# A change to a kernel

A Trainium2 kernel in raw Bass. Each change is traced through the code before it is run; then its result is given, and at the end why.

## The inputs

From the reference program:

~~~python
D_MODEL = 2048
BATCH = 1
SEQ = 256
DEPTH = 1
DEC_BATCH = 8
DEC_SEQ = 1
PAST_LEN = 2048
PAGE_SIZE = 128
S5_WIDTH = D_MODEL // 2
S5_GROUP = 16
S5_GROUPS = S5_WIDTH // S5_GROUP
S5_STATE = 64
HG_WIDTH = D_MODEL // 2
HG_HEAD_DIM = 128
HG_HEADS = HG_WIDTH // HG_HEAD_DIM
HG_CHUNK = 64
SPLIT_SIZES = (S5_WIDTH, HG_WIDTH, HG_WIDTH, HG_WIDTH, HG_WIDTH, D_MODEL, D_MODEL)
IN_COLS = sum(SPLIT_SIZES)
SPLIT_POINTS = tuple(np.cumsum(SPLIT_SIZES)[:-1].tolist())
N_GROUPS = 4
EXPERTS_PER_GROUP = 8
N_EXPERTS = N_GROUPS * EXPERTS_PER_GROUP
TOP_K = 2
D_EXPERT = 256
PLE_DIM = 256
DEEPNORM_ALPHA = (2 * DEPTH) ** 0.25
DEEPNORM_BETA = (8 * DEPTH) ** -0.25
LN_EPS = 1e-5
RMS_EPS = 1e-6
DT_MIN = 1e-3
DT_MAX = 1e-1
kernel_name = "s5_hgrn2_gated_parallel_hiermoe_decoder_step"
F32 = jnp.float32
~~~

The reference program's inputs, by name, type and shape:

~~~text
x_prompt: float32 [1, 256, 2048]
x_sample: float32 [8, 1, 2048]
p_prompt: float32 [1, 1, 256, 256]
p_sample: float32 [1, 8, 1, 256]
state_s5_re: float32 [1, 8, 64, 64]
state_s5_im: float32 [1, 8, 64, 64]
state_hgrn: float32 [1, 8, 8, 128, 128]
w_in: float32 [1, 2048, 9216]
s5_lambda_re: float32 [1, 64, 64]
s5_lambda_im: float32 [1, 64, 64]
s5_log_dt: float32 [1, 64]
s5_b_re: float32 [1, 64, 64, 16]
s5_b_im: float32 [1, 64, 64, 16]
s5_c_re: float32 [1, 64, 16, 64]
s5_c_im: float32 [1, 64, 16, 64]
s5_d: float32 [1, 1024]
s5_w_glu: float32 [1, 1024, 1024]
hg_lower_bounds: float32 [1, 1024]
hg_norm_gain: float32 [1, 128]
w_branch_a: float32 [1, 1024, 2048]
w_branch_b: float32 [1, 1024, 2048]
w_out: float32 [1, 2048, 2048]
ln1_gain: float32 [1, 2048]
ln1_bias: float32 [1, 2048]
w_group_router: float32 [1, 2048, 4]
b_group_router: float32 [1, 4]
w_expert_router: float32 [1, 2048, 32]
b_expert_router: float32 [1, 32]
w_exp_gate: float32 [1, 32, 2048, 256]
w_exp_up: float32 [1, 32, 2048, 256]
w_exp_down: float32 [1, 32, 256, 2048]
w_ple_proj: float32 [1, 256, 2048]
w_ple_gate: float32 [1, 2048, 2048]
ln2_gain: float32 [1, 2048]
ln2_bias: float32 [1, 2048]
~~~

## The kernel

This version passes the check below. Parts that the changes do not touch are left out, as marked.

~~~python
from contextlib import ExitStack
import numpy as np
import concourse.bass as bass
from concourse import mybir
F32 = mybir.dt.float32
F32R = mybir.dt.float32r
I32 = mybir.dt.int32
U32 = mybir.dt.uint32
ALU = mybir.AluOpType
ACT = mybir.ActivationFunctionType
AX_X = mybir.AxisListType.X
P = 128
D = 2048
KD = D // P
T = 256
NB = 8
NT = T + NB
HALF = 128
W = 1024
KW = W // P
NST = 32
HEADS = 8
HG = 4
GROUPS, EPG, FE = 4, 8, 256
NEXP = GROUPS * EPG
RM = 10
FILLERS = (40, 12)
FIXED = 8
# ... lines 29 to 67 left out
N_IN, N_GLU, N_BB, N_BA, N_O, N_END = 0, 72, 76, 84, 92, 108
SPLIT_IN = 8
def is_split(n):
    return n < 4 * SPLIT_IN or n >= N_GLU
def split_count(n):
    return n if n <= 4 * SPLIT_IN else (4 * SPLIT_IN if n <= N_GLU else n - N_GLU + 4 * SPLIT_IN)
def build(nc, t, outs):
    base = (nc.sbuf_base + 63) // 64 * 64
    end = nc.sbuf_usable_end
    R_CONST = base
    R_XT = R_CONST + 17920
    R_Z = R_XT + KD * NT * 4
    ZSZ = KW * NT * 4
    R_GAB = R_Z + 5 * ZSZ
    R_RAW = R_GAB + 2 * KD * NT * 4
    R_HI = R_RAW + RD * 8192
    R_AR = R_HI + RH * 8192
    assert R_AR + 59520 <= end
    used_const = [R_CONST]
    def at(name, off, shape, dt=F32):
        return nc.alloc_sbuf_tensor_at(name, shape, dt, offset=off)
    def const(name, shape, dt=F32):
        size = 4
        for s in shape[1:]:
            size *= s
        off = used_const[0]
        used_const[0] = off + (size + 31) // 32 * 32
        assert used_const[0] <= R_XT, name
# ... lines 96 to 101 left out
    maskJ, maskC, maskB = small[:, 0:4], small[:, 4:6], small[:, 6:8]
# ... lines 103 to 107 left out
    dskip = const("dskip", [P, KW])
    gnorm = const("gnorm", [P, 1])
    lbraw = const("lbraw", [P, KW])
    lb = const("lb", [P, KW])
    oml = const("oml", [P, KW])
# ... lines 113 to 115 left out
    fin = const("fin", [P, 2, NST])
    finT_at = used_const[0]
    finT = const("finT", [NST, 2, 128])
    ab = const("ab", [P, 2, NST])
    mag = const("mag", [P, NST])
# ... lines 121 to 124 left out
    XT = at("XT", R_XT, [P, KD, NT])
    U = at("U", R_Z, [P, KW, NT])
    Q = at("Q", R_Z + ZSZ, [P, KW, NT])
    FG = at("FG", R_Z + 2 * ZSZ, [P, KW, NT])
    IV = at("IV", R_Z + 3 * ZSZ, [P, KW, NT])
    G = at("G", R_Z + 4 * ZSZ, [P, KW, NT])
    GA = at("GA", R_GAB, [P, KD, NT])
    GB = at("GB", R_GAB + KD * NT * 4, [P, KD, NT])
    XH = at("XH", R_GAB, [P, KD, NT], F32R)
    XL = at("XL", R_GAB + KD * NT * 4, [P, KD, NT], F32R)
# ... lines 135 to 137 left out
    xtok = at("xtok", R_AR, [P, 3, D])
    Pr = at("Pr", R_AR, [P, NST, HALF])
    Pi = at("Pi", R_AR + 16384, [P, NST, HALF])
    BBT = at("BBT", R_AR + 32768, [P, 2, KW, 128])
    CT = at("CT", R_AR + 40960, [P, 2, KW, 128])
    wA = at("wA", R_AR + 49152, [P, 2, T])
    wB = at("wB", R_AR + 51200, [P, 2, T])
    ws = at("ws", R_AR + 53248, [P, 2, T])
    xst = at("xst", R_AR + 55296, [P, 2, 2, T])
    o = R_Z + 3 * ZSZ
    braw = at("braw", o, [P, 2, NST, 16])
    craw = at("craw", o + 4096, [P, 2, KW, 64])
    o = R_Z + 4 * ZSZ
    yblk = at("yblk", o, [P, 2, NST, 32])
# ... lines 152 to 157 stand in the diff
    o = R_AR + 49152
    parnat = at("parnat", o, [NST, 3, 128])
    snat = at("snat", o + 1536, [P, 2, 2, 128])
    dtn = at("dtn", o + 3584, [NST, 2])
    sT = at("sT", o + 3616, [P, 2, 256])
    ublk = at("ublk", o + 5664, [P, KW, 4, NB])
    st1 = at("st1", o + 6688, [P, 256])
    st2 = at("st2", o + 7712, [P, 256])
    assert o + 8736 <= R_AR + 59392
    PP = at("PP", R_AR, [P, HG, T])
    SS = at("SS", R_AR + 4096, [P, HG, T])
    kt = at("kt", R_AR + 8192, [P, 2, HG, T])
    qt = at("qt", R_AR + 16384, [P, 2, HG, T])
# ... lines 171 to 174 left out
    S0 = at("S0", R_AR + 41088, [P, HG, 128])
    stS = at("stS", R_AR + 43136, [P, 2, NB, 128])
    sktok = at("sktok", R_AR + 51328, [NB, HG * 128])
# ... lines 178 to 188 stand in the diff
    YBL = at("YBL", R_AR + 5 * ZSZ, [P, KW, NT], F32R)
    MH = at("MH", R_Z + ZSZ, [P, KD, NT], F32R)
    ML = at("ML", R_Z + 3 * ZSZ, [P, KD, NT], F32R)
    htok = at("htok", R_AR, [P, 3, D])
    wrr = at("wrr", R_AR + 40960, [P, KD, 36])
# ... lines 194 to 196 left out
    HT = at("HT", R_XT, [P, KD, NT])
    plebuf = at("plebuf", sigtmp_at, [P, 4, NT])
    atok = at("atok", R_Z, [P, 3, D])
    hH = at("hH", R_AR + 24576, [P, 2, KD, 128], F32R)
    hL = at("hL", R_AR, [P, 2, KD, 128], F32R)
    hS = at("hS", R_AR + 52384, [P, KD, 128], F32R)
    assert R_AR + 52384 + 8192 <= end
# ... lines 204 to 208 left out
    Xg = at("Xg", R_Z + 24576, [P, KD, 256])
# ... lines 210 to 215 left out
    ln2 = at("ln2", R_Z + 24576, [P, 2, D])
    ln2row = at("ln2row", finT_at, [16, 256])
    ynorm = at("ynorm", R_GAB, [P, 3, D])
    logT = at("logT", R_Z + 40960, [36, NT])
    wrb = at("wrb", R_AR + 43264, [P, KD, 36])
    lnrow = at("lnrow", R_AR + 45568, [KD, 2, 128])
# ... lines 222 to 259 left out
    ln1 = const("ln1", [P, 2, KD])
    lnk = const("lnk", [P, 2, KD])
# ... lines 262 to 267 left out
    flag = const("flag", [P, 1], I32)
    order = const("order", [P, NEXP], I32)
    with ExitStack() as ctx:
        def sem(name):
# ... lines 272 to 278 stand in the diff
        m_land = [sem(f"expert_chunk_landed{n}") for n in range(RM)]
        hi_done, lo_done, chunk_used = sem("high_done"), sem("low_done"), sem("chunk_used")
        acc_ready = sem("tile_summed")
        acc_read = [sem(f"bank{m}_read") for m in range(4)]
# ... lines 283 to 287 left out
        a_hi, a_lo, a_raw = sem("act_high"), sem("act_low"), sem("act_raw")
# ... lines 289 to 296 left out
        yt_ready, gelu_done = sem("y_ready"), sem("gelu_done")
        outT, st_out = sem("states_transposed"), sem("stores_done")
# ... lines 299 to 303 left out
        h_fin, h_done = sem("hg_final"), sem("hg_done")
# ... lines 305 to 325 left out
        def chunk(n):
# ... lines 327 to 329 left out
            if n < N_GLU:
                return view(t["w_in"], n % 4, n // 4, 4, 512)
            if n < N_BB:
                return view(t["s5_w_glu"], (n - N_GLU) % 2, (n - N_GLU) // 2, 4, 512)
            if n < N_BA:
                return view(t["w_branch_b"], (n - N_BB) % 2, (n - N_BB) // 2, 4, 512)
            if n < N_O:
                return view(t["w_branch_a"], (n - N_BA) % 2, (n - N_BA) // 2, 4, 512)
            return view(t["w_out"], (n - N_O) % 4, (n - N_O) // 4, 4, 512)
        def ahead_of(n):
# ... lines 340 to 346 stand in the diff
        steps = [0, 1, 1.75, 2.5, 3.25, 4, 4.75, 5.25, 5.75, 6.25, 6.75, 7.5, 8.25, 9, 9.75, 10.5]
        hg_quarter = {}
        for hg in range(2):
            for p, at_ in enumerate(steps):
# ... lines 351 to 400 left out
        def by_feature(x):
            return x.rearrange("p (k f) -> p f k", k=KD)
# ... lines 403 to 405 left out
        def summed(eng, blk, m):
# ... lines 407 to 409 left out
            for b0, n0, kqs in ((BLK_O, N_O, 4), (BLK_BA, N_BA, 2), (BLK_BB, N_BB, 2),
                                (BLK_GLU, N_GLU, 2), (BLK_IN, N_IN, 4)):
                if blk >= b0:
                    eng.wait_ge(chunk_used, n0 + kqs * (blk - b0 + 1))
# ... lines 414 to 416 left out
        def _(pe):
# ... lines 418 to 429 left out
                return nc.tensor.matmul(out, w, x, start=start, stop=stop)
            def mm3(out, wh, wl, xh, xl, start, stop):
                mm(out, wh, xh, start, False)
                mm(out, wh, xl, False, False)
                return mm(out, wl, xh, False, stop)
# ... lines 435 to 441 stand in the diff
                                               ident[0:tn, 0:tn])
                last.then_inc(misc_ready, 1)
            def dense_chunk(n, blk, nk, kq, last_kq, xh, xl, xraw, slot, hslot, ahead=None):
                for m in range(4):
# ... lines 446 to 449 left out
                    for k in range(nk):
                        cols = slice(k * 512 + m * 128, k * 512 + (m + 1) * 128)
                        first, stop = kq == 0 and k == 0, last_kq and k == nk - 1
                        kx = kq * nk + k
                        if xh is None:
                            ins = mm(bank[m][:, 0:NT], raw[:, slot, cols], xraw[:, kx], first, stop)
                        else:
                            ins = mm3(bank[m][:, 0:NT], hi[:, hslot, cols], lo[:, slot, cols],
                                      xh[:, kx], xl[:, kx], first, stop)
                    if last_kq and m < 3:
                        ins.then_inc(acc_ready, 1)
                ins.then_inc(chunk_used, 1)
            def s5_b(tau):
                k, j = divmod(tau, 4)
                rows = slice(32 * j, 32 * j + 32)
                if tau >= 2:
                    pe.wait_ge(bu_read, tau - 1)
                for ri in range(2):
                    last = mm(bank[4 + tau % 2][:, ri * T:(ri + 1) * T], BBT[rows, ri, k, :],
                              U[rows, k, 0:T], True, True)
                last.then_inc(bu_ready, 1)
            ybank = {}
            def s5_c(tau):
                k, j = divmod(tau, 4)
# ... lines 474 to 476 left out
                pe.wait_ge(xt_ready, tau + 1)
# ... lines 478 to 486 left out
            def hgrn(hg, p):
# ... lines 488 to 502 left out
                if p <= 7:
                    if p:
                        pe.wait_ge(h_q, 7 * hg + p)
                    else:
                        pe.wait_ge(bu_read, NST)
                    for hp in range(2):
# ... lines 509 to 511 left out
                        for q in range(4):
                            hh, c = 2 * hp + q // 2, q % 2
                            cs = slice(c * 128, (c + 1) * 128)
# ... lines 515 to 570 left out
            for c in range(N_GLU):
# ... lines 572 to 619 left out
                if c == S5_END:
                    s5_c(NST - 2)
                    s5_c(NST - 1)
                    pe.wait_ge(yt_ready, KW)
# ... lines 624 to 645 left out
            def dense(n0, n1, blk0, kqs, xh, xl, after=None, parts=(0, 0)):
                for n in range(n0, n1):
                    kq, blk = (n - n0) % kqs, blk0 + (n - n0) // kqs
                    if n - n0 < parts[1]:
                        pe.wait_ge(a_lo, parts[0] + kq)
# ... lines 651 to 658 left out
            pe.wait_ge(a_lo, 3)
# ... lines 660 to 685 left out
            def to_tokens(name, src, ready):
                def go(j):
                    pe.wait_ge(ready, j + 1)
# ... lines 689 to 707 left out
            def fixed_counts():
                b = side("fixed")
                pe.wait_ge(oh_ready, 2)
                for tt, (t0, tn) in enumerate(TOK):
                    cs = slice(tt * FIXED, (tt + 1) * FIXED)
# ... lines 713 to 718 left out
            def counts():
                b = side("rank")
                pe.wait_ge(oh_ready, 3)
                for tt, (t0, tn) in enumerate(TOK):
                    cs = slice(tt * NEXP, (tt + 1) * NEXP)
# ... lines 724 to 738 left out
            def ple_gate(cb, kq):
                c = m_at["pg", cb, kq]
                m_landed(pe, c)
                if cb == 0 and kq == 0:
                    pe.wait_ge(ht_done, KD)
# ... lines 744 to 962 left out
        def _(sp):
            cc = t["consts"]
            def small_inputs():
# ... lines 966 to 979 left out
                sp.dma_start(small[:, :], cc[:, C_MJ:C_MJ + 24]).then_inc(s_const, 16)
                sp.dma_start(rowsel[:, :, :], cc[0:HG, C_RS:C_RS + 512].rearrange("p (h n) -> p h n", h=HG)).then_inc(
                    s_const, 16)
# ... lines 983 to 990 stand in the diff
                    s_x[i], 16)
            sp.dma_start(dtn[:, :], t["s5_log_dt"][0].rearrange("(t g) -> t g", g=2)).then_inc(s_par, 16)
            for i, n in enumerate(("s5_lambda_re", "s5_lambda_im")):
                sp.dma_start(parnat[:, i, :], t[n][0].rearrange("(t g) n -> t (g n)", g=2)).then_inc(s_par, 16)
            for n in range(N_END):
                if n == 3:
                    small_inputs()
                if n >= RD:
                    sp.wait_ge(chunk_used, n - RD + 1)
# ... lines 1000 to 1002 left out
            def slot_free(c):
                if c >= RM:
                    sp.wait_ge(m_used, c - RM + 1)
                elif c < 4:
                    sp.wait_ge(a_lo, 9)
                elif c < 8:
                    sp.wait_ge(chunk_used, N_END - RD + c - 4 + 1)
                else:
                    sp.wait_ge(chunk_used, N_END - RH + c - 8 + 1)
# ... lines 1012 to 1061 left out
            def store_rows(again):
                for tt, (t0, tn) in enumerate(TOK):
                    dst = outs[0][0, t0:t0 + tn, :] if tt < 2 else outs[1].rearrange("b a d -> (b a) d")
                    for half in range(2 if tt < 2 else 1):
                        cs = slice(1024 * half, 1024 * (half + 1)) if tt < 2 else slice(0, D)
                        sp.wait_ge(f_out, 6 * again + (2 * tt + half + 1 if tt < 2 else 6))
                        sp.dma_start(dst[:, cs], ynorm[0:tn, tt, cs]).then_inc(y_out, 16)
# ... lines 1069 to 1079 left out
        def _(pool):
            def state_view(x, h):
                return x[0, :, h].rearrange("b k v -> k b v")
            for k in range(KD):
                side_read(pool, ("x", k))
                nc.gpsimd.tensor_tensor(XL[:, k, :], XT[:, k, :], XH[:, k, :].bitcast(F32),
                                        ALU.subtract).then_inc(xt_done, 1)
            pool.wait_ge(trig_done, 3)
            for n, w in enumerate(LEVELS[:-1]):
                cr = Pr[:, :, w - 1:w].to_broadcast([P, NST, w])
                ci = Pi[:, :, w - 1:w].to_broadcast([P, NST, w])
                for i, (dst, x, y, op) in enumerate(((Pr, cr, ci, ALU.subtract), (Pi, ci, cr, ALU.add))):
                    tmp = ptmp[:, :, 0:w]
                    new = dst[:, :, w:2 * w]
                    nc.gpsimd.tensor_tensor(tmp, Pr[:, :, 0:w], x, ALU.mult).then_inc(tab_part, 1)
                    nc.gpsimd.tensor_tensor(new, Pi[:, :, 0:w], y, ALU.mult).then_inc(tab_part, 1)
                    pool.wait_ge(tab_part, 4 * n + 2 * i + 2)
                    nc.gpsimd.tensor_tensor(new, tmp, new, op).then_inc(tab_done, 2)
                    pool.wait_ge(tab_done, 4 * n + 2 * i + 2)
            pool.wait_ge(outT, 1)
            for ri in range(2):
                pool.dma_start(outs[2 + ri].rearrange("a b (t g) n -> (a b t) (g n)", g=2),
                               finT[:, ri, :]).then_inc(st_out, 16)
            pool.wait_ge(outT, 2)
            for ri in range(2):
                pool.dma_start(outs[5 + ri][0].rearrange("(r b) (t g) n -> (b t) r (g n)", r=2, g=2),
                               xs[:, ri, :].rearrange("p (r n) -> p r n", r=2)).then_inc(st_out, 16)
            pool.wait_ge(xt_used, NST)
            for h in range(2):
                pool.dma_start(stS[:, h % 2], state_view(t["state_hgrn"], h)).then_inc(h_stq[h % 2], 16)
            for h in range(HEADS):
# ... lines 1111 to 1114 left out
                    pool.wait_ge(misc_ready, misc[("o", hg, hh)][0] + 1)
                    pool.wait_ge(h_sto[h % 2], 16 * (h // 2 + 1))
                    pool.dma_start(stS[:, h % 2], state_view(t["state_hgrn"], h + 2)).then_inc(h_stq[h % 2], 16)
                if hh == HG - 1:
# ... lines 1119 to 1125 stand in the diff
            pool.wait_ge(chunk_used, N_BA)
            with nc.allow_non_contiguous_dma(reason="router columns, a feature on each partition"):
                pool.dma_start(wrr[:, :, 0:4], t["w_group_router"][0].rearrange("(k p) g -> p k g", p=P)).then_inc(
                    r_ld, 16)
# ... lines 1130 to 1136 left out
            pool.wait_ge(st_out, 16 * 4)
            for i, n in enumerate(("ln2_gain", "ln2_bias")):
                pool.dma_start(ln2row[8 * i:8 * i + 8, :], t[n][0].rearrange("(r n) -> r n", r=8)).then_inc(ln2_ld, 16)
            pool.wait_ge(chunk_used, N_END)
# ... lines 1141 to 1146 left out
            pool.wait_ge(st_out, 16 * 6)
# ... lines 1148 to 1150 left out
        def _(act):
# ... lines 1152 to 1155 left out
            for k in range(KD):
                b, read = side(("x", k))
                nc.scalar.activation(XH[:, k, :], b[:, 0:NT], ACT.Copy).then_inc(xh_done, 1)
                if k == 7:
                    act.wait_ge(landed[0], 16)
                    nc.scalar.activation(hi[:, 0, :], raw[:, 0, :], ACT.Copy).then_inc(hi_done, 1)
            act.wait_ge(s_par, 48)
            nc.scalar.activation(dtn[:, :], dtn[:, :], ACT.Exp).then_inc(dt_exp, 1)
            def high(n):
                s = split_count(n)
                act.wait_ge(landed[n % RD], 16 * (n // RD + 1))
                if s >= RH:
                    prev = n - RH if n - RH >= N_GLU or n < N_GLU else 4 * SPLIT_IN - RH + (n - N_GLU)
                    act.wait_ge(chunk_used, prev + 1)
                nc.scalar.activation(hi[:, s % RH, :], raw[:, n % RD, :], ACT.Copy).then_inc(hi_done, 1)
            def hgrn(hg, p):
                if p == 0:
                    for n, name in enumerate((("v", hg, 0), ("v", hg, 1), ("sv", hg), ("sk", hg))):
                        b, read = side(name)
                        if n < 2:
                            nc.scalar.activation(vtok[:, n].rearrange("p h v -> p (h v)"), b[:, :],
                                                 ACT.Copy).then_inc(read, 1)
                        else:
                            nc.scalar.activation((svtok, sktok)[n - 2][:, :], b[0:NB, :], ACT.Copy).then_inc(
                                read, 1)
                if p == 8:
                    for c in range(2):
                        b, read = side(("k", hg, c))
                        nc.scalar.activation(ktok[:, c].rearrange("p h v -> p (h v)"), b[:, :],
                                             ACT.Copy).then_inc(read, 1)
                if p == 9:
                    b, read = side(("S", hg, 0))
                    nc.scalar.activation(S0[:, :, :].rearrange("p h v -> p (h v)"), b[:, :],
                                         ACT.Copy).then_inc(read, 1)
                if 11 <= p <= 14:
                    hh = p - 11
                    b, read = side(("o", hg, hh))
                    nc.scalar.activation(O4[:, hh, :], b[:, 0:NT], ACT.Copy)
                    nc.scalar.activation(sq[:, hh, :], b[:, 0:NT], ACT.Square).then_inc(read, 1)
# ... lines 1195 to 1200 stand in the diff
                    high(c + 1)
                if c == 1:
                    act.wait_ge(ang_ready, 1)
# ... lines 1204 to 1207 left out
                if c == 2:
                    act.wait_ge(ang_ready, 2)
                    nc.scalar.activation(Pi[:, :, 0], par[:, 4], ACT.Sin).then_inc(trig_done, 1)
                    nc.scalar.activation(Pr[:, :, 0], par[:, 5], ACT.Sin).then_inc(trig_done, 1)
                if c == 5 or c == 6:
                    for ri in range(2):
                        for half in range(2):
                            b, read = side((c, ri, half))
                            dst = (BBT, CT)[c - 5][:, ri, half * 4:half * 4 + 4, :].rearrange("p k n -> p (k n)")
                            nc.scalar.activation(dst, b[:, :], ACT.Copy,
                                                 scale=-1.0 if c == 6 and ri else 1.0).then_inc(read, 1)
                if c == 7:
                    b, read = side("s")
                    nc.scalar.activation(sT[:, :, :].rearrange("p r n -> p (r n)"), b[:, :], ACT.Copy).then_inc(
                        read, 1)
                if c == S5_END + 1:
                    act.wait_ge(yt_ready, KW)
# ... lines 1225 to 1230 stand in the diff
                        summed(act, blk, m)
                        src = bank[m][:, 0:NT]
                        z, j = J // KW, J % KW
                        if z in (1, 4):
                            n = (z == 4) * KW + j
# ... lines 1236 to 1240 left out
                        if z == 5 and j == 0:
                            act.wait_ge(chunk_used, 4 * SPLIT_IN)
                        dst = (U, Q, FG, IV, G)[z][:, j] if z < 5 else (
# ... lines 1244 to 1257 stand in the diff
                    high(ahead)
                if N_GLU < n <= N_BB and n % 2 == 0:
                    js = slice(4 * ((n - N_GLU) // 2 - 1), 4 * ((n - N_GLU) // 2))
                    bulk(YAH[:, js, :], U[:, js, :], (a_raw, (n - N_GLU) // 2))
                if N_BA < n <= N_O and n % 2 == 0:
                    js = slice(4 * ((n - N_BA) // 2 - 1), 4 * ((n - N_BA) // 2))
                    bulk(MH[:, js, :], GA[:, js, :], (a_raw, 2 + (n - N_BA) // 2))
                if n < N_BB and n % 2 == 1:
                    blk, b0 = (n - N_GLU) // 2, BLK_GLU
                    for m in range(4):
                        summed(act, BLK_GLU + blk, m)
                        k = 2 * KW + 4 * blk + m
# ... lines 1270 to 1272 left out
                if n == N_O:
                    for k in range(2):
                        b, read = side(f"p{k}")
                        nc.scalar.activation(pT[:, k, :], b[:, 0:NT], ACT.Copy).then_inc(read, 1)
                def to_htok(j):
                    for tt, (t0, tn) in enumerate(TOK):
                        b, read = side(("h", j, tt))
                        act.wait_ge(stat_done, 3 * j + tt + 1)
                        nc.scalar.activation(by_feature(htok[0:tn, tt, :])[:, 32 * j:32 * j + 32, :],
                                             b[0:tn, :].rearrange("p (f k) -> p f k", k=KD),
                                             ACT.Copy).then_inc(read, 1)
# ... lines 1284 to 1288 left out
                if n == N_END - 1:
                    to_htok(3)
                    act.wait_ge(logT_done, 1)
                    nc.scalar.activation(logT[:, :], bank[7][0:36, 0:NT], ACT.Copy).then_inc(logT_read, 1)
# ... lines 1293 to 1305 left out
            nc.scalar.activation(hS[0:NB], by_k(htok[0:NB, 2, :]), ACT.Copy).then_inc(h_high, 1)
            for tt in range(2):
                nc.scalar.activation(hH[:, tt], by_k(htok[:, tt, :]), ACT.Copy).then_inc(h_high, 1)
# ... lines 1309 to 1324 left out
            def slots(rnd, g):
                b, read = side(("st", rnd, g))
                nc.scalar.activation(SelT[:, g % 2, :], b[:, 0:NT], ACT.Copy).then_inc(read, 1)
# ... lines 1328 to 1334 left out
            def gather(rnd, blk, u):
                b, read = side(("ga", rnd, blk, u))
                n = 128 * len(BLOCKS[rnd][blk])
                for k in range(2 * u, 2 * u + 2):
                    cs = slice(k % 2 * 256, k % 2 * 256 + n)
# ... lines 1340 to 1342 left out
            def store(rnd, g):
                for nb in range(4):
# ... lines 1345 to 1351 left out
                    nc.scalar.activation(outh[:, nb % 2, :], bank[nb][:, :], ACT.Copy).then_inc(out_high, 1)
# ... lines 1353 to 1355 left out
            def turn(rnd, g):
                b, read = side(("hid", rnd, g))
                nc.scalar.activation(hidT[:, :, :].rearrange("p j s -> p (j s)"), b[:, 0:256], ACT.Copy).then_inc(
# ... lines 1359 to 1385 left out
            def norm_rows(again):
                for r in range(8):
# ... lines 1388 to 1390 left out
                    nc.scalar.activation(ln2[:, r // 4, (r % 4) * 512:(r % 4 + 1) * 512], b[:, :],
                                         ACT.Copy).then_inc(read, 1)
# ... lines 1393 to 1406 left out
        def _(dve):
# ... lines 1408 to 1410 left out
            def link(ins):
                count[0] += 1
                ins.then_inc(chain, 1)
            def settle():
                dve.wait_ge(chain, count[0])
# ... lines 1416 to 1419 left out
            def low(n):
                s = split_count(n)
                dve.wait_ge(hi_done, s + 1)
                v.tensor_tensor(lo[:, n % RD, :], raw[:, n % RD, :], hi[:, s % RH, :].bitcast(F32),
                                ALU.subtract).then_inc(lo_done, 1)
# ... lines 1425 to 1460 left out
            def params_2():
# ... lines 1462 to 1482 left out
                link(v.tensor_tensor(par[:, 12], par[:, 12], par[:, 13], ALU.subtract))
# ... lines 1484 to 1487 left out
            def input_matrix():
                zr = par[:, 10].unsqueeze(2).to_broadcast([P, NST, 16])
                zi = par[:, 12].unsqueeze(2).to_broadcast([P, NST, 16])
                dve.wait_ge(s_bc, 16 * 6)
                for ri, (x, y, op) in enumerate(((0, 1, ALU.subtract), (1, 0, ALU.add))):
# ... lines 1493 to 1501 left out
            def output_matrix():
                for ri in range(2):
                    for half in range(2):
                        side_read(dve, (5, ri, half))
                for ri in range(2):
                    dst = yblk[:, ri].rearrange("p t c -> p (t c)").rearrange("p (k g n) -> p k g n", g=2, n=64)
# ... lines 1508 to 1514 stand in the diff
                cr = Pr[:, :, w - 1:w].to_broadcast([P, NST, w])
# ... lines 1516 to 1531 stand in the diff
                b, read = side("bus")
                def bt(x):
                    return x.rearrange("p (b t) -> p b t", b=NB)
                ar = ab[:, 0].unsqueeze(1).to_broadcast([P, NB, NST])
                ai = ab[:, 1].unsqueeze(1).to_broadcast([P, NB, NST])
                for ri, (x, y, op) in enumerate(((ar, ai, ALU.subtract), (ai, ar, ALU.add))):
# ... lines 1538 to 1542 left out
                    link(v.tensor_tensor(xs[:, ri].rearrange("p (b t) -> p t b", b=NB),
                                         st1[:, :].rearrange("p (b t) -> p t b", b=NB),
                                         b[:, ri * 256:(ri + 1) * 256].rearrange("p (t b) -> p t b", b=NB),
# ... lines 1546 to 1548 left out
            def s5(tau):
                dve.wait_ge(bu_ready, tau + 1)
                bu = bank[4 + tau % 2][:, :].rearrange("p (r h t) -> p r h t", r=2, h=2)
                x = xst[:, tau % 2]
                def tab(tb):
                    return tb[:, tau, :].unsqueeze(1).to_broadcast([P, 2, HALF])
                for ri in range(2):
                    pa, pb = tab(Pr), tab(Pi)
# ... lines 1557 to 1561 left out
                dve.wait_ge(bu_read, tau + 1)
# ... lines 1563 to 1565 left out
                if tau >= 2:
                    dve.wait_ge(xt_used, tau - 1)
# ... lines 1568 to 1583 left out
                dve.wait_ge(xt_ready, tau + 1)
                settle()
                link(v.tensor_copy(fin[:, :, tau], x[:, :, T - 1]))
            def s5_y(k):
# ... lines 1588 to 1592 left out
                if k == KW - 1:
# ... lines 1594 to 1596 left out
                    v.memset(told, 0.0).then_inc(yt_ready, KW)
# ... lines 1598 to 1655 left out
            def hgrn(hg, p):
                H0 = hg * HG
                if p == 0:
                    for m in range(4):
                        dve.wait_ge(acc_read[m], 6)
                    if hg == 0:
                        lower_bounds()
                        dve.wait_ge(xt_used, NST)
# ... lines 1664 to 1670 left out
                    if hg:
                        dve.wait_ge(st_out, 16 * 5)
# ... lines 1673 to 1678 left out
                if 1 <= p <= 7:
                    if p < 7:
                        level(hg, p + 1)
                    else:
                        dve.wait_ge(h_sc, 16 * hg + 14)
                        v.tensor_tensor(kt[:, 0], kk[:, :, 0:T], SS[:, :, :], ALU.mult).then_inc(h_kts, 1)
# ... lines 1685 to 1729 left out
                if p == 15:
                    for hh in range(HG):
                        b, read = side(("rb", hg, hh))
                        h = H0 + hh
                        v.scalar_tensor_tensor(out=O4[:, hh, :], in0=O4[:, hh, :], scalar=gnorm[:, 0:1],
                                               in1=b[:, 0:NT], op0=ALU.mult, op1=ALU.mult).then_inc(read, 1)
                        side_read(dve, ("rb", hg, hh))
                        link(v.tensor_tensor(G[:, h, :], G[:, h, :], O4[:, hh, :], ALU.mult))
                    settle()
                    if hg == 1:
                        v.memset(told, 0.0).then_inc(h_done, 1)
            for c in range(N_GLU):
                if c + 1 < 4 * SPLIT_IN:
                    low(c + 1)
                if c == 0:
                    dve.wait_ge(dt_exp, 1)
                    v.tensor_copy(parnat[:, 2, :].rearrange("t (g n) -> t g n", g=2),
                                  dtn[:, :].unsqueeze(2).to_broadcast([NST, 2, 64])).then_inc(dt_wide, 1)
                if c == 1:
                    params_1()
                    dve.wait_ge(s_vec, 48)
                    v.tensor_tensor(lbraw[:, :], lbraw[:, :], lbraw[:, :], ALU.subtract).then_inc(lb_diff, 1)
# ... lines 1752 to 1756 left out
                if c == 5:
                    output_matrix()
                if c == 8:
# ... lines 1760 to 1767 stand in the diff
                        s5_y(tau // 4 - 1)
                if c == S5_END:
                    s5_y(KW - 1)
                    b, read = side("fin")
                    v.tensor_copy(finT[:, :, :].rearrange("p r n -> p (r n)"), b[0:NST, 0:256]).then_inc(read, 1)
                    side_read(dve, "fin")
                    v.memset(told, 0.0).then_inc(outT, 1)
                    b, read = side("xso")
                    v.tensor_copy(xs[:, :, :].rearrange("p r n -> p (r n)"), b[:, :]).then_inc(read, 1)
                    side_read(dve, "xso")
# ... lines 1778 to 1783 stand in the diff
                        J = 4 * blk + m
                        n = (blk >= 8) * KW + J % KW
# ... lines 1786 to 1797 stand in the diff
                b, read = side("log")
                for tt, (t0, tn) in enumerate(TOK):
                    link(v.scalar_tensor_tensor(out=logit[0:tn, tt, :], in0=wall[0:tn, 0, :],
                                                scalar=nmr[0:tn, tt:tt + 1], in1=wall[0:tn, 1, :],
# ... lines 1802 to 1819 left out
                v.tensor_tensor(gex[:, :, :], logit[:, :, 0:4], gmx[:, :, 0:1].to_broadcast([P, 3, 4]),
                                ALU.subtract).then_inc(gm_neg, 1)
# ... lines 1822 to 1824 left out
                last = v.tensor_tensor(oh[:, :, :], iota[:, 0:4].unsqueeze(1).to_broadcast([P, 3, 4]),
# ... lines 1826 to 1828 left out
            def experts_of_tokens():
# ... lines 1830 to 1841 left out
                v.tensor_tensor(rsm[:, :, 0], emx[:, :, 1], emx[:, :, 0], ALU.subtract).then_inc(e_diff, 1)
# ... lines 1843 to 1975 left out
            for n in range(N_GLU, N_END):
                for ahead in ahead_of(n):
                    low(ahead)
                if N_GLU < n <= N_BB and n % 2 == 0:
                    i = (n - N_GLU) // 2
                    js = slice(4 * i - 4, 4 * i)
                    dve.wait_ge(a_hi, 3 + i)
                    v.tensor_tensor(YAL[:, js, :], U[:, js, :], YAH[:, js, :].bitcast(F32),
                                    ALU.subtract).then_inc(a_lo, 1)
                if N_BA < n <= N_O and n % 2 == 0:
                    i = (n - N_BA) // 2
                    js = slice(4 * i - 4, 4 * i)
                    dve.wait_ge(a_hi, 5 + i)
                    v.tensor_tensor(ML[:, js, :], GA[:, js, :], MH[:, js, :].bitcast(F32),
                                    ALU.subtract).then_inc(a_lo, 1)
# ... lines 1991 to 2006 left out
                if N_BA <= n < N_O and n % 2 == 1:
# ... lines 2008 to 2013 left out
                    js = slice(4 * blk, 4 * blk + 4)
                    for m in range(4):
                        dve.wait_ge(acc_read[m], BLK_BA + blk + 1)
                    v.tensor_tensor(GA[:, js, :], GA[:, js, :], GB[:, js, :], ALU.add).then_inc(a_raw, 1)
# ... lines 2018 to 2029 left out
                if n == N_O:
                    b, read = side("lnk")
                    dve.wait_ge(r_ld, 64)
                    v.tensor_copy(lnk[:, :, :].rearrange("p i k -> p (i k)"), b[:, 0:2 * KD]).then_inc(read, 1)
# ... lines 2034 to 2077 left out
            def h_low(tt, half):
                ks = slice(8 * half, 8 * half + 8)
                v.tensor_tensor(hL[:, tt, ks], by_k(htok[:, tt, :])[:, ks], hH[:, tt, ks].bitcast(F32),
                                ALU.subtract).then_inc(split_done, 1)
            def h_lows():
                dve.wait_ge(h_high, 3)
                dve.wait_ge(misc_ready, misc["ga", 0, 0, 7][0] + 1)
                v.tensor_tensor(hS[32:32 + NB], by_k(htok[0:NB, 2, :]), hS[0:NB].bitcast(F32),
                                ALU.subtract).then_inc(split_done, 1)
# ... lines 2087 to 2112 left out
            def ple_add(cb):
                for tt, (t0, tn) in enumerate(TOK):
                    b, read = side(("ple", cb, tt))
                    cs = slice(cb * 512, (cb + 1) * 512)
                    v.tensor_tensor(atok[0:tn, tt, cs], atok[0:tn, tt, cs], b[0:tn, :], ALU.add).then_inc(read, 1)
# ... lines 2118 to 2133 left out
            def scatter(rnd, g, nb):
                for tt, (t0, tn) in enumerate(TOK):
                    b, read = side(("sc", rnd, g, nb, tt))
                    cs = slice(nb * 512, (nb + 1) * 512)
                    v.tensor_tensor(atok[0:tn, tt, cs], atok[0:tn, tt, cs], b[0:tn, :], ALU.add).then_inc(read, 1)
# ... lines 2139 to 2141 left out
            def store(rnd, g, nb):
                dve.wait_ge(out_high, 4 * (first_group[rnd] + g) + nb + 1)
                v.tensor_tensor(outl[:, nb % 2, :], bank[nb][:, :], outh[:, nb % 2, :].bitcast(F32),
                                ALU.subtract).then_inc(out_low, 1)
# ... lines 2146 to 2223 left out
            def final_norm(again):
# ... lines 2225 to 2238 left out
                for tt, (t0, tn) in enumerate(TOK):
                    for step in range(2):
                        for half in range(2):
                            cs = slice(1024 * half, 1024 * (half + 1))
                            if step == 0:
                                v.scalar_tensor_tensor(out=ynorm[0:tn, tt, cs], in0=atok[0:tn, tt, cs],
                                                       scalar=mv[0:tn, tt, 0:1], in1=ln2[0:tn, 0, cs],
                                                       op0=ALU.subtract, op1=ALU.mult).then_inc(gained, 1)
# ... lines 2247 to 2281 left out
~~~

## The check

Each version is built for the chip and then run in the instruction-level simulator with its race detector on. The run must end, and the outputs must be finite and agree with the reference within bounds. A version can fail by a data race, a semaphore race, a deadlock, NaN or inf, wrong values, a read of memory that it has not written, or a refusal by the build. The simulator fills memory that was never written with NaN and refuses most reads of bytes that still belong to an earlier tile.

## Change 1, to the kernel above

~~~diff
--- before.py
+++ after.py
@@ -152,6 +152,7 @@
     o = R_Z + ZSZ
     ptmp = at("ptmp", o, [P, NST, 64])
     o = R_Z + 2 * ZSZ
+    ptmp2 = at("ptmp2", o, [P, NST, 64])
     bbz = at("bbz", o, [P, 2, NST, 16])
     btmp = at("btmp", o + 4096, [P, NST, 16])
     par = at("par", o + 6144, [P, 16, NST])
@@ -178,11 +179,11 @@
     svtok = at("svtok", R_AR + 53376, [NB, HG * 128])
     svblk = at("svblk", R_AR + 55424, [NB, NB, 128])
     Sf = at("Sf", R_AR + 4096, [P, HG, 128])
-    O4 = at("O4", R_AR + 8192, [P, HG, NT])
-    sq = at("sq", R_AR + 12448, [P, HG, NT])
+    O4 = at("O4", R_AR + ZSZ, [P, HG, NT])
+    sq = at("sq", R_AR + 28672, [P, HG, NT])
     rr = at("rr", R_AR + 24576, [HG, 2, NT])
     YGH = at("YGH", R_AR, [P, KW, NT], F32R)
-    YGL = at("YGL", R_AR + ZSZ, [P, KW, NT], F32R)
+    YGL = at("YGL", R_AR + 6 * ZSZ, [P, KW, NT], F32R)
     YAH = at("YAH", R_AR + 2 * ZSZ, [P, KW, NT], F32R)
     YAL = at("YAL", R_AR + 3 * ZSZ, [P, KW, NT], F32R)
     YBH = at("YBH", R_AR + 4 * ZSZ, [P, KW, NT], F32R)
@@ -272,7 +273,7 @@
             return ctx.enter_context(nc.semaphore(name))
         bank = [ctx.enter_context(nc.psum_tensor(f"bank{n}", [P, 512], F32)) for n in range(8)]
         s_const, s_id, s_vec = sem("const_loaded"), sem("identity_loaded"), sem("vectors_loaded")
-        s_x = [sem("x_left_loaded"), sem("x_right_loaded")]
+        s_x = [sem("x_quarter0_loaded"), sem("x_quarter1_loaded"), sem("x_right_loaded")]
         s_par, s_bc = sem("s5_params_loaded"), sem("s5_bc_loaded")
         ln_ld, p_ld, r_ld, ln2_ld = sem("ln1_loaded"), sem("p_loaded"), sem("router_loaded"), sem("ln2_loaded")
         landed = [sem(f"chunk_landed{s}") for s in range(RD)]
@@ -340,7 +341,7 @@
             return (n + 1,) if n + 1 < N_END else ()
         s5_at = {}
         for tau in range(NST):
-            c = 12 + 2 * tau if tau < 10 else 32 + (tau - 10) * 4 // 5
+            c = 13 + 2 * tau if tau < 10 else 32 + (tau - 10) * 4 // 5
             s5_at.setdefault(c, []).append(tau)
         S5_END = 32 + 21 * 4 // 5 + 1
         hg_at = {}
@@ -435,7 +436,7 @@
             pe.wait_ge(s_id, 16)
             for k in range(KD):
                 if k % (KD // 2) == 0:
-                    pe.wait_ge(s_x[k // (KD // 2)], 48)
+                    pe.wait_ge(s_x[min(k // 4, 2)], 48)
                 b = side(("x", k))
                 for tt, (t0, tn) in enumerate(TOK):
                     last = nc.tensor.transpose(b[:, t0:t0 + tn], xtok[0:tn, tt, k * 128:(k + 1) * 128],
@@ -983,8 +984,7 @@
                 sp.dma_start(masks[:, :, :], cc[:, C_MASK:C_END].rearrange("p (h n) -> p h n", h=8)).then_inc(
                     s_const, 16)
             sp.dma_start(ident[:, :], cc[:, C_ID:C_ID + 128]).then_inc(s_id, 16)
-            for i in range(2):
-                cs = slice(i * D // 2, (i + 1) * D // 2)
+            for i, cs in enumerate((slice(0, D // 4), slice(D // 4, D // 2), slice(D // 2, D))):
                 sp.dma_start(xtok[:, 0:2, cs], t["x_prompt"][0][:, cs].rearrange("(t p) d -> p t d", p=P)).then_inc(
                     s_x[i], 32)
                 sp.dma_start(xtok[0:NB, 2, cs], t["x_sample"].rearrange("b a d -> (b a) d")[:, cs]).then_inc(
@@ -1119,7 +1119,7 @@
                     pool.wait_ge(h_fin, hg + 1)
                     pool.dma_start(outs[4][0, 0, hg * HG:(hg + 1) * HG].rearrange("h k v -> k h v"),
                                    Sf[:, :, :]).then_inc(st_out, 16)
-            pool.wait_ge(a_lo, 3)
+            pool.wait_ge(chunk_used, N_BB)
             pool.dma_start(ptok[:, 0:2, :], t["p_prompt"][0, 0].rearrange("(t p) c -> p t c", p=P)).then_inc(
                 p_ld, 16)
             pool.dma_start(ptok[0:NB, 2, :], t["p_sample"][0].rearrange("b a c -> (b a) c")).then_inc(p_ld, 32)
@@ -1195,6 +1195,9 @@
                 if p == 14:
                     act.wait_ge(h_ms, hg + 1)
                     nc.scalar.activation(rr[:, 1, :], rr[:, 0, :], ACT.Sqrt).then_inc(h_sqrt, 1)
+            def bulk(xh, xraw, ready):
+                act.wait_ge(*ready)
+                nc.scalar.activation(xh, xraw, ACT.Copy).then_inc(a_hi, 1)
             for c in range(N_GLU):
                 blk = c // 4
                 if c + 1 < 4 * SPLIT_IN:
@@ -1225,6 +1228,12 @@
                     nc.scalar.activation(U[:, :, :], U[:, :, :], ACT.Gelu_apprx_tanh).then_inc(gelu_done, 1)
                 for hg, p in hg_at.get(c, []):
                     hgrn(hg, p)
+                    if (hg, p) == (1, 13):
+                        act.wait_ge(st_out, 16 * 6)
+                        for i in range(2):
+                            bulk(YGH[:, 4 * i:4 * i + 4, :], U[:, 4 * i:4 * i + 4, :], (gelu_done, 1))
+                if c == N_GLU - 1:
+                    high(N_GLU)
                 if c % 4 == 3:
                     for m in range(4):
                         J = blk * 4 + m
@@ -1244,14 +1253,6 @@
                             GA[:, J - 5 * KW] if J < 5 * KW + KD else GB[:, J - 5 * KW - KD])
                         nc.scalar.activation(dst, src, ACT.Copy if z in (0, 3) else ACT.Sigmoid).then_inc(
                             acc_read[m], 1)
-            def bulk(xh, xraw, ready):
-                act.wait_ge(*ready)
-                nc.scalar.activation(xh, xraw, ACT.Copy).then_inc(a_hi, 1)
-            high(N_GLU)
-            act.wait_ge(h_done, 1)
-            act.wait_ge(st_out, 16 * 6)
-            for i in range(2):
-                bulk(YGH[:, 4 * i:4 * i + 4, :], U[:, 4 * i:4 * i + 4, :], (gelu_done, 1))
             bulk(YBH[:, :, :], G[:, :, :], (h_done, 1))
             for n in range(N_GLU, N_END):
                 for ahead in ahead_of(n):
@@ -1508,7 +1509,7 @@
                     for g in range(2):
                         last = v.tensor_scalar(dst[:, :, g, :], craw[:, ri], maskC[:, g:g + 1], None, ALU.mult)
                 last.then_inc(blk_ready, 1)
-            def last_powers(i):
+            def last_powers(i, steps):
                 w = LEVELS[-1]
                 if i == 0:
                     dve.wait_ge(tab_done, 4 * (len(LEVELS) - 1))
@@ -1516,16 +1517,20 @@
                 ci = Pi[:, :, w - 1:w].to_broadcast([P, NST, w])
                 dst, x, y, op = ((Pr, cr, ci, ALU.subtract), (Pi, ci, cr, ALU.add))[i]
                 new = dst[:, :, w:2 * w]
-                link(v.tensor_tensor(ptmp[:, :, :], Pr[:, :, 0:w], x, ALU.mult))
-                link(v.tensor_tensor(new, Pi[:, :, 0:w], y, ALU.mult))
-                settle()
-                link(v.tensor_tensor(new, ptmp[:, :, :], new, op))
-                settle()
+                if 0 in steps:
+                    link(v.tensor_tensor(ptmp2[:, :, :], Pr[:, :, 0:w], x, ALU.mult))
+                if 1 in steps:
+                    link(v.tensor_tensor(new, Pi[:, :, 0:w], y, ALU.mult))
+                    settle()
+                if 2 in steps:
+                    link(v.tensor_tensor(new, ptmp2[:, :, :], new, op))
+                    settle()
             def spread_u():
                 for m in range(4):
                     dve.wait_ge(acc_read[m], 2)
                 for j in range(4):
-                    last = v.tensor_scalar(ublk[:, :, j, :], U[:, :, T:NT], maskJ[:, j:j + 1], None, ALU.mult)
+                    last = v.tensor_tensor(ublk[:, :, j, :], U[:, :, T:NT],
+                                           maskJ[:, j:j + 1].unsqueeze(2).to_broadcast([P, KW, NB]), ALU.mult)
                 last.then_inc(ublk_ready, 1)
             def sample_states():
                 side_read(dve, "s")
@@ -1760,8 +1765,11 @@
                     spread_u()
                 if c == 9:
                     sample_states()
-                if c in (10, 11):
-                    last_powers(c - 10)
+                    last_powers(0, (0, 1, 2))
+                if c == 10:
+                    last_powers(1, (0,))
+                if c == 12:
+                    last_powers(1, (1, 2))
                 for tau in s5_at.get(c, []):
                     s5(tau)
                     if tau % 4 == 1 and tau > 4:
@@ -1778,6 +1786,14 @@
                     v.memset(told, 0.0).then_inc(outT, 1)
                 for hg, p in hg_at.get(c, []):
                     hgrn(hg, p)
+                    if (hg, p) == (1, 13):
+                        for i in range(2):
+                            js = slice(4 * i, 4 * i + 4)
+                            dve.wait_ge(a_hi, 1 + i)
+                            v.tensor_tensor(YGL[:, js, :], U[:, js, :], YGH[:, js, :].bitcast(F32),
+                                            ALU.subtract).then_inc(a_lo, 1)
+                if c == N_GLU - 1:
+                    low(N_GLU)
                 blk = c // 4
                 if c % 4 == 3 and blk in (2, 3, 8, 9):
                     for m in range(4):
@@ -1786,12 +1802,6 @@
                         dve.wait_ge(sig_ready, n + 1)
                         v.tensor_tensor((Q, G)[blk >= 8][:, J % KW, :], bank[m][:, 0:NT], sigtmp[:, n % 2, :],
                                         ALU.mult).then_inc(acc_read[m], 1)
-            low(N_GLU)
-            for i in range(2):
-                js = slice(4 * i, 4 * i + 4)
-                dve.wait_ge(a_hi, 1 + i)
-                v.tensor_tensor(YGL[:, js, :], U[:, js, :], YGH[:, js, :].bitcast(F32),
-                                ALU.subtract).then_inc(a_lo, 1)
             dve.wait_ge(a_hi, 3)
             v.tensor_tensor(YBL[:, :, :], G[:, :, :], YBH[:, :, :].bitcast(F32), ALU.subtract).then_inc(a_lo, 1)
             def groups_of_tokens():
~~~

### Trace

1. The diff, in order.
- `ptmp2` is a new [P, 32, 64] buffer at R_Z + 2*ZSZ.
- `O4` moves to R_AR + 8448, `sq` to R_AR + 28672, and `YGL` to R_AR + 50688.
- `s_x` grows from two semaphores to three.
- S5 steps for tau < 10 move from chunk 12 + 2 tau to 13 + 2 tau.
- The PE wait in the x transposes takes index `min(k // 4, 2)`.
- The x load is cut into columns 0:512, 512:1024 and 1024:2048.
- The pool wait before the `ptok` loads becomes `chunk_used >= N_BB`.
- - The `YGH`/`YGL` splits, `high(N_GLU)` and `low(N_GLU)` move into the N_GLU loops.
- `last_powers` is divided into steps; `spread_u` uses `tensor_tensor`.

2. x load, sync side. ZSZ = 8*264*4 = 8448. For each i, one `dma_start` fills `xtok[:, 0:2, cs]` with `then_inc(s_x[i], 32)`, and a second fills `xtok[0:NB, 2, cs]` and ends in `s_x[i], 16)`. Each semaphore therefore reaches 48 when its own columns have landed. `s_x[0]` covers columns 0..511, `s_x[1]` covers 512..1023, and `s_x[2]` covers 1024..2047. The totals agree with the constant 48.

3. x transposes, PE side. The loop is `for k in range(KD)`, KD = 16, and the wait stands under `if k % (KD // 2) == 0:`, that is k % 8 == 0. The trips are:
- k = 0: the guard holds, min(0, 2) = 0, and PE waits for `s_x[0]` >= 48. It reads columns 0..127, which are covered.
- k = 3: no wait; columns 384..511 are covered by `s_x[0]`.
- k = 4: 4 % 8 = 4, so no wait. The read is `xtok[0:tn, tt, 512:640]`, whose writer increments `s_x[1]`.
- k = 7: no wait; columns 896..1023, again under `s_x[1]`.
- k = 8: min(2, 2) = 2, and PE waits for `s_x[2]` >= 48. Columns 1024..1151 are covered.
- k = 15: columns 1920..2047, covered.

The index was made for a wait every four trips, but the guard still opens every eight. `s_x[1]` is never selected here.

4. Could something else order the second quarter before k = 4? The other visible wait ahead of the loop is `pe.wait_ge(s_id, 16)`, which concerns `ident`. In the loop, `side(("x", k))` picks a bank. Any bank-reuse wait there follows from readers of earlier transposes: the ACT copy into `XH` and the pool subtract into `XL`. Those depend on k < 4 data and on nothing from the second quarter. The body of `side` is left out, but it is a bank handshake by its uses.

5. Could `s_x[0]` imply the second quarter through the queue? The second-quarter DMAs are issued after the first on the same sync queue. The Trainium skill (DMA: Bandwidth & Descriptors) states that nothing orders DMAs across the 16 engines, and that the ordering available is the full completion count of the DMA's own semaphore. Here the awaited DMA is even the earlier one, so it could say nothing about a later one. The wait on `s_x[2]` at k = 8 comes after the four unguarded trips in PE order. The DMA write of columns 512..1023 and the PE reads at k = 4..7 are unordered on every schedule.

6. `ptmp2` spans 32*64*4 = 8192 bytes from R_Z + 2*ZSZ, covering `bbz` (4096), `btmp` (2048) and `par` (2048). Are those dead at c = 9? `par[:, 4]` and `par[:, 5]` are read by ACT at c == 2, whose `trig_done` the pool awaits before the table that `last_powers` awaits through `tab_done`. `output_matrix` waits `side_read(dve, (5, ri, half))`, which puts the ACT copies of `BBT`, hence the transposes of the input matrix, before it. `FG`, which shares the bytes, is z == 2, written from c = 19; step 2 runs at c == 12. This move looks sound, and it keeps step 2 clear of `Q`, whose first products come at c = 11.

7. The S5 shift. Tau 0 now falls at c = 13, after `last_powers(1, (1, 2))` at c == 12 on the same DVE queue, and that call ends in `settle()`. The step list does not use `new` before its product: step 0 writes only `ptmp2`, and step 1 settles before step 2. No gap appears here.

8. `spread_u`: `U[:, :, T:NT]` is [P, 8, 8]; `maskJ[:, j:j + 1].unsqueeze(2)` is [P, 1, 1] broadcast to [P, 8, 8]. Both inputs are SBUF tensors starting at partition 0, so the quadrants agree. The shapes match.

9. Moved HGRN buffers. `O4` spans 8448..12672 and `sq` 28672..32896, relative to R_AR. `YGH` spans 0..8448, so it ends exactly where `O4` begins; that is why `O4` moved. `Sf` at 4096..6144 lies under `YGH`, and ACT waits `st_out` >= 96, which includes the final `Sf` store.

10. `YGL` spans 50688..59136. `stS` spans 43136..51328, so the last 640 bytes of its odd half are shared, as are `sktok`, `svtok` and most of `svblk`. Is head 7 finished with them at (1, 13)? The `a_hi` wait carries the `st_out` wait of ACT, but the lines that read and store `stS` are left out. This stays undecided and is not needed for the finding.

11. Moved waits. The removed `act.wait_ge(h_done, 1)` survives in the `YBH` bulk call. `a_hi` still counts 1, 2 for `YGH` and 3 for `YBH`, and DVE waits 1, 2, 3 in that order. The pool wait on `chunk_used` >= N_BB comes after the GLU chunks, the users of `YGH` and `YGL`, which is later than the old one.

12. Weighing. The earliest fault is in the opening transposes: PE reads `xtok` columns 512..1023 at k = 4..7 with no wait on `s_x[1]`. It exists on every schedule, and if the DMA is late the bytes are also unwritten NaN. With the race detector on, the unordered DMA write and PE read are the expected first report; the `YGL` overlap would come far later. The forecast is a data race on `xtok`.

Verdict before the run: it fails with a data race (chance of passing: 3 in 100).

### Result

The version failed with a data race.

~~~text
RaceCondition: Single-core race (core 0)
READ(xtok_84) without proper synchronization with prior op WRITE(xtok_84) that updates x_quarter1_loaded to 32, but this READ only waited on x_quarter1_loaded >= 0. The prior op is SDMA packets on HWDGE queue of SP (qSPDynamicHW) engines 0,1,2,3,4,5,6,7,8,9,10,11,12,13,14,15 (#3 on engine 0).
Prior Instruction I-18825 :  SP DMACopy out=[dt.float32@xtok_84_set+512:[[6144, 128], [2048, 2], [1, 512]]] in=[dt.float32@in_x_prompt_set+512:[[2048, 128], [262144, 2], [1, 512]]] queue=qSPDynamicHW mode=Copy oob_is_err=True cce_op=AluOpType.bypass single_packet=False ant_dge_precooked=True  update:S[x_quarter1_loaded]+=32
Current Instruction I-226 :  PE Matmult wait:S[side_bank4_read]>=1 out=[dt.float32@bank4_set:[[512, 128], [1, 128]]] in=[dt.float32@ident_49_set:[[128, 128], [1, 128]], dt.float32@xtok_84_set+512:[[6144, 128], [1, 128]]] start_tensor_calc=True stop_tensor_calc=True is_transpose=True tile_size=(128, 128) tile_position=(0, 0) 
~~~

## Trying a fix

Step 3 found this fault: the reported read at `xtok` offset 512 is the k = 4 transpose, the message's PE Matmult, with `x_quarter1_loaded` waited only to 0. The guard must also open at k = 4, so that `s_x[1]` is awaited to 48.

~~~diff
--- before.py
+++ after.py
@@ -436,5 +436,5 @@
             pe.wait_ge(s_id, 16)
             for k in range(KD):
-                if k % (KD // 2) == 0:
+                if k in (0, 4, 8):
                     pe.wait_ge(s_x[min(k // 4, 2)], 48)
                 b = side(("x", k))
~~~

PE now waits for 48 on `s_x[0]`, `s_x[1]` and `s_x[2]` at k = 0, 4 and 8, each before the first read of its columns. Each semaphore gets 32 + 16, so no count is out of reach. The remaining risk is a fault that the early stop hid: `YGL` at 50688 overlaps the end of `stS`, and the readers and stores of head 7 are left out. A pass is more likely than not. Chance of passing: 80 in 100.

The patched version failed with a data race.

~~~text
RaceCondition: Single-core race (core 0)
READ(stS_117) without proper synchronization with prior op WRITE(YGL_126) which is DVE instruction #1013, but this READ is only synchronized with DVE instructions through #1012.
Prior Instruction I-29784 : DVE TensorTensor wait:S[act_high]>=1 out=[dt.float32r@YGL_126_set:[[2112, 128], [1, 1056]]] in=[dt.float32@U_72_set:[[2112, 128], [1, 1056]], dt.float32@YGH_125_set:[[2112, 128], [1, 1056]]] op=AluOpType.subtract  update:S[act_low]++1
Current Instruction I-3373 :  PE Matmult out=[dt.float32@bank6_set+262:[[512, 128], [1, 1]]] in=[dt.float32@Q_73_set+2110:[[2112, 128], [1, 1]], dt.float32@stS_117_set+1792:[[2048, 128], [1, 128]]] start_tensor_calc=True stop_tensor_calc=True tile_size=(128, 128) tile_position=(0, 0) 
~~~

### A second try, on top of the first

The first fault is gone, and one that it hid now shows. The DVE subtract of the first `YGL` half, after `hgrn(1, 13)`, writes 50688..54912 past R_AR. The PE read at `stS` element 1792 is slot 1, sample 6 (1024 + 6*128), from byte 50304 to 50816; `Q` element 2110 is 7*264 + 262, so this is head 7. ACT reads `("o", 1, 3)` at p = 14, so its product may follow the p = 13 write. Moving `YGL` and this block set it off. The write must follow that product. At p = 15 DVE reads the `rb` banks, likely filled by PE after every head's product. The old place under `O4` is no choice for a write at p = 13: `O4` is still in use then. The `a_hi` wait stays, as it carries `st_out` >= 96.

~~~diff
--- before.py
+++ after.py
@@ -1787,5 +1787,5 @@
                 for hg, p in hg_at.get(c, []):
                     hgrn(hg, p)
-                    if (hg, p) == (1, 13):
+                    if (hg, p) == (1, 15):
                         for i in range(2):
                             js = slice(4 * i, 4 * i + 4)
~~~

After p = 15 the DVE queue has waited for PE results that follow head 7's reads of `stS`, so both `YGL` halves come later. `a_lo` still counts 1, 2, then 3 for `YBL`, and PE's printed wait for 3 stands after the loop, so no circular wait is seen. The left-out head 7 store is likely covered by `st_out`. Another overlap among `sq`, `YGH` and left-out buffers remains possible, though a pass is more likely. Chance of passing: 82 in 100.

The patched version passed the check.

The run confirms that both reported races are gone, and nothing about a chip, where the patched version was not run. The two patches together cure both faults. It gives up running the `YGL` splits at p = 13: they follow p = 15, while the `YGH` copies stay. That the `rb` banks follow the products was a guess at left-out lines. That `st_out` covers the head 7 store was a guess too: two stores of `finT`, two of `xs` and two of `Sf` make up its 96, and the second of `Sf` follows the head 7 store on the pool's queue. What orders the head 7 store before the `YGL` write is that `Sf` store behind it, with ACT's wait for `st_out` >= 96 and DVE's wait for `a_hi`. `YGL` still shares bytes with `stS`, so that order protects them, together with the order of the write after PE's read for head 7.

## Why change 1 failed

A read must be ordered after the completed load of its own piece, here by a wait on that piece's semaphore. Before the change one cut held the left half, so the wait at k = 0 covered k = 0..7. A chip could be harmed too: PE could transpose stale bytes (not run).

Bytes that two tensors share may be rewritten only after the last read. Before, `YGL` lay clear of `stS`, and its subtracts stood after the N_GLU loop, behind all `hgrn` steps.

The trace in hindsight. The forecast of a data race on `xtok` was right, and by the real cause. Step 3 decided it by running the trips; steps 4 and 5 closed the ways out, the side-bank handshake and queue order.

One clause of step 4 is false: the pool subtract into `XL` reads `XT` and `XH`, which are in SBUF, and GpSimd cannot access PSUM, so it is no reader of the bank. The step's conclusion stands without it. Step 11's claim that the new pool wait is later than the old one is not shown by the printed lines: the third `a_lo` count comes from `YBL`, while the splits for the GLU chunks raise only the first two.

Step 4 leaned on the unprinted body of `side`; the wait printed for I-226 bears it out. Step 10 counted the 640 shared bytes rightly and left open whether head 7 was finished at (1, 13). The first run stopped before that point, and the second answered it: PE's read of `stS` was not ordered with the `YGL` write. The `a_hi` wait carries ACT's wait for stores, which does not order that PE read. The patched version keeps the moves of steps 6 to 9, and its pass is consistent with those steps, though no run tested them alone.

To carry over. When a load is cut into more pieces with a semaphore each, run the consumer's guard together with its index for every trip, and check that each semaphore is awaited before the first read of its piece. When a buffer and its write both move, find the last reader of every byte it now shares, and do not leave a counted overlap undecided because an earlier fault was found.
